# A change to a kernel

A Trainium2 kernel in raw Bass. Each change is traced through the code before it is run; then its result is given, and at the end why.

## The inputs

From the reference program:

~~~python
D_MODEL = 1024
BATCH = 1
SEQ = 256
DEPTH = 1
MIX_WIDTH = D_MODEL
HEAD_DIM = 64
SWA_Q_HEADS = 8
SWA_KV_HEADS = 2
SWA_GROUP = SWA_Q_HEADS // SWA_KV_HEADS
WINDOW = 128
BLOCK = 128
DIFF_HEADS = 4
DIFF_VDIM = 2 * HEAD_DIM
Q_BLOCK = 128
SWA_Q_COLS = SWA_Q_HEADS * HEAD_DIM
SWA_KV_COLS = SWA_KV_HEADS * HEAD_DIM
DIFF_QK_COLS = DIFF_HEADS * 2 * HEAD_DIM
DIFF_V_COLS = DIFF_HEADS * DIFF_VDIM
IN_COLS = SWA_Q_COLS + 2 * SWA_KV_COLS + 2 * DIFF_QK_COLS + DIFF_V_COLS
SWA_OUT = SWA_Q_HEADS * HEAD_DIM
DIFF_OUT = DIFF_HEADS * DIFF_VDIM
MEM_LEN = 256
CROSS_HEADS = 4
CROSS_HEAD_DIM = D_MODEL // CROSS_HEADS
D_FF = 4 * D_MODEL
ROPE_THETA = 10000.0
NORM_EPS = 1e-5
DEPTH_2 = 2
D_FF_2 = 2816
N_EVEN = (DEPTH_2 + 1) // 2
N_ODD = DEPTH_2 // 2
N_ADA = 9
EPS = 1e-6
NEG_INF = -1e30
CONV_WIDTH = 512
CONV_GROUPS = 8
CONV_TAPS = 3
MLA_HEADS = 8
MLA_NOPE = 64
MLA_ROPE = 32
MLA_V = 64
Q_LORA = 256
KV_LORA = 128
HY_IN = 3 * CONV_WIDTH + Q_LORA + KV_LORA + MLA_ROPE
def setup_inputs(seed=0):
    out = dict(first_inputs(seed))
    for name, value in second_inputs(seed + 1).items():
        if name != "x":
            out[name + "_2"] = value
    return out
def setup_inputs(seed=0):
    import zlib
    import numpy as np
    out = dict(_drawn_inputs(seed))
    spreads = {}
    factors = {'g_mix': 3.006,
     'sinks': 7.919,
     'lambda_q1': 3.711,
     'lambda_k2': 8.0,
     'g_diff': 4.324,
     'g_cross': 8.0,
     'g_mem': 8.0,
     'g_mlp': 3.185,
     'g_final': 2.747,
     'norm_g_2': 5.022,
     'final_g_2': 8.43,
     'hy_q_norm_2': 60.353,
     'hy_kv_norm_2': 64.0,
     'nsa_cmp_pe_2': 57.976,
     'nsa_gate_b_2': 64.0,
     'nsa_cmp_w1_2': 3.115}
    for name, (base, spread) in spreads.items():
        noise = np.random.default_rng([zlib.crc32(name.encode()), seed]).standard_normal(out[name].shape)
        drawn = base * np.exp(spread * noise) if base else spread * noise
        out[name] = __import__('jax').numpy.asarray(drawn.astype(out[name].dtype))
    for name, factor in factors.items():
        out[name] = (out[name] * factor).astype(out[name].dtype)
    return out
~~~

## The kernel

This version passes the check below. Parts that the changes do not touch are left out, as marked.

~~~python
import itertools
import math
from contextlib import ExitStack
import numpy as np
import concourse.bass as bass
from concourse import mybir
F32 = mybir.dt.float32
F32R = mybir.dt.float32r
I32 = mybir.dt.int32
ALU = mybir.AluOpType
ACT = mybir.ActivationFunctionType
AX = mybir.AxisListType
P = 128
S = 256
NT = S // P
D = 1024
# ... lines 17 to 30 left out
C1 = 6.28125
C2 = float(np.floor((TWO_PI - C1) * 2.0 ** 21) / 2.0 ** 21)
C3 = TWO_PI - C1 - C2
PI_LOW = 3.1415925
LAM_INIT = 0.8 - 0.6 * math.exp(0.0)
SWA_SCALE = HD ** -0.5
CROSS_SCALE = 256 ** -0.5
MLA_SCALE = 96 ** -0.5
NC = (S - 32) // 16 + 1
# ... lines 40 to 45 stand in the diff
    def add(self, who):
        self.who.append(who)
        return len(self.who) - 1
    def emptied(self, engine, n):
        return sum(engine in w for w in self.who[:n + 1])
def at(j, f):
    if isinstance(j, int):
        return f(j)
    step = f(3) - f(2)
    assert f(4) - f(3) == step
    return f(2) if step == 0 else j * step + (f(2) - 2 * step)
class Plan:
    def __init__(self, A):
        self.A = A
        self.T, self.U = Turns(), Turns()
# ... lines 61 to 127 left out
    def rounds(self, n, who):
        return [self.T.add(w) for w in (who if isinstance(who, (list, tuple)) else [who] * n)]
# ... lines 130 to 134 left out
    def linear(self, w, K, N, dst, name, chunk0=0, side=None, tables=False, flush=None, lhs="a",
# ... lines 136 to 143 left out
        for c0, w_, to in blocks:
            per = kcs if kcs * w_ <= UNIT else 4
            fills = [self.U.add("A") for _ in range(NT)]
# ... lines 147 to 185 left out
    def out_first(self, o, nb, tts=(0, 1)):
# ... lines 187 to 190 left out
        self.stage("out_first", splits=o["splits"] if 0 in tts else [], u=o["u"], nb=nb, bank=o["banks"][nb], tts=tts,
                   k0=o["k0"], taken=o["taken"][nb], left=self.left[o["k0"]:o["k0"] + 4])
    def out_rest(self, o):
# ... lines 194 to 200 left out
        assert all(what == "ada_in" for e in ev for what, _ in e)
# ... lines 202 to 206 left out
    def edge(self, acc, scale=None, shift=None, eps=1e-6, mod=None, rescale=False, last=False):
        st = dict(acc=acc, scale=scale, shift=shift, eps=eps, mod=mod, last=last)
# ... lines 209 to 246 left out
        st["low"] = (acc or {}).get("low")
# ... lines 248 to 250 left out
        st, self.edge_open = self.edge_open, None
        st["turns"].append(self.rounds(2, ["D", "A"]))
        return dict(kind="edge_post", edge=st, splits=self.tick(b - 2, b + 1))
    def norm_stats(self, src, width, scale, shift=None, chunk0=0, eps=1e-6, to="a"):
        n = self.norms
        self.norms += 1
        st = dict(n=n, src=src, width=width, scale=scale, shift=shift, chunk0=chunk0, eps=eps, to=to,
                  turn=len(self.T.who), need=self.last_fill)
# ... lines 259 to 261 left out
        st.update(squares=dict(self.n_squares), rstd=[self.n_rstd - 1, self.n_rstd])
# ... lines 263 to 269 left out
    def norm_turn(self, st, col0=0, width=None, **to):
        st = dict(st, col0=col0, width=width or st["width"], lo0=self.norm_rounds, hi0=self.n_hi, **to)
# ... lines 272 to 281 left out
    def gate(self, layer, m):
# ... lines 283 to 285 left out
        self.stage("gate", last=last, t=self.T.add("A"), need=self.x_ready, n=self.n_gates, layer=layer, m=m)
    def turned(self, kind, n, who, **kw):
        r = self.rounds(n, who)
        self.keys_turned = r
        return self.stage(kind, rounds=r, after=self.last_fill, **kw)
    def o_turn(self, c0, ready, n=None):
        r = self.rounds(2, "AD")
        for c in range(c0, c0 + 4):
            self.left[c] = ("T", r[(c - c0) // 2])
# ... lines 295 to 324 left out
    def ada_out(self, m):
# ... lines 326 to 329 left out
        t = self.T.add("D")
# ... lines 331 to 341 left out
    def ada_start(self):
        layer, b = self.ada_todo.pop(0)
        m = dict(layer=layer, b=b, n=self.ada_n, age=0, scores=len(self.groups), norms=self.norm_seen)
# ... lines 345 to 347 left out
    def mlp(self, kind, w_up, w_down, n, hb, gate, name):
# ... lines 349 to 352 left out
        def up_unit(j, k0, nk):
            rows = up_v[:, k0:k0 + nk, :]
            if kind == "relu2":
                return self.unit(lambda _: rows[:, :, j * hb:(j + 1) * hb], nk, hb)
            both = rows.rearrange("p a (s f) -> p a s f", s=2)
            return self.unit(lambda _: both[:, :, :, j * hb:(j + 1) * hb], nk, 512, 2)
        def down_unit(j, k0, nk):
            k0 += (j - 1) * (hb // P)
            return self.unit(lambda _: down_v[:, k0:k0 + nk, :], nk, D)
# ... lines 362 to 372 left out
        def hid_turn(tt, fills, base):
            t = self.T.add("AD")
            return t, ("hidT", dict(tt=tt, t=t, fill=fills[tt], base=base))
        double = kind == "swiglu"
        for j in range(n):
            e, us = [], {}
            fills = [self.U.add("D"), self.U.add("D")]
# ... lines 380 to 424 left out
    def mlp_tail(self, j, down_unit, downs, t_last, fills, last_base, base, hid_turn):
# ... lines 426 to 447 left out
        for i in range(2):
# ... lines 449 to 453 left out
            t = self.T.add("AD")
            e.append(("hidP", dict(pair=i, t=t, fill=fills[1])))
# ... lines 456 to 467 left out
def make_plan(A):
# ... lines 469 to 486 left out
    def attend_head(which, turned, ahead):
        heads[which] = dict(groups=attention_groups(p, which), ahead=ahead, turned=list(turned))
        p.stage("attend_head", which=which, **heads[which])
    def attend(which, turned, w, gate, nest, k0=0, late=None):
        head = heads.get(which, dict(ahead=0))
        groups = head.get("groups") or attention_groups(p, which)
        out[:] = [dict(p.out_begin(w, gate, k0), half=groups[len(groups) // 2 - 1])]
        p.stage("attend", which=which, turned=turned, groups=groups, nest=attention_turns(p, groups, nest),
                head=which in heads, ahead=head["ahead"], late=late)
    def first_half(n=None):
        return lambda: p.o_turn(0, "U" if n is None else "nsa", out[0]["half"]["fill"] if n is None else n)
# ... lines 498 to 502 left out
    def diff(tt):
        return (lambda: p.stage("diff_sums", tt=tt, fill=p.groups[2 * tt + 1]["fill"]),
                lambda: p.stage("diff_scale", tt=tt))
    def last_fill():
        return p.groups[-1]["fill"]
    def first_end():
        p.o_turn_tiles(0, "U", last_fill())
        p.out_first(out[0], 1, (1,))
    def rest_then_early():
        p.o_turn(4, "U", last_fill())
        p.out_first(out[0], 1)
    late = {}
    def first_head():
        p.turned("qk1", 4, ["A", "D", "A", "D"], rows="diff", roped=2)
        attend_head("first", p.keys_turned, 2)
    def first_rest():
        p.turned("qk1", 3, ["A", "D", "A"], rows="swa", roped=2)
        late[4] = p.keys_turned
    p.linear(A["w_ckv"][0], D, 2 * D, "zc", "w_ckv", side=after_in, lhs="ha", inner={6: first_head})
    attend("first", list(heads["first"]["turned"]), A["w_out"][0], None,
           {0: first_rest, 4: diff(0)[0], 5: diff(0)[1], 6: diff(1)[0], 7: diff_end, 8: early(0), 9: early(1, 0), 10: first_end}, 4, late)
# ... lines 524 to 530 stand in the diff
    acc = p.out_rest(out[0])
    p.wide, p.zc_left = True, (p.groups[-1]["fill"], 0)
    p.edge(acc, ("prm", G_MLP), eps=1e-5)
    acc = p.mlp("relu2", A["w_up"][0], A["w_down"][0], N1, HB1, None, "mlp")
    for layer in range(2):
        p.edge(acc, ("mod", 0), (layer, 0), mod=(layer, 0), rescale=layer == 0)
        acc = p.mlp("swiglu", A["ff_w13_2"][layer, 0], A["ff_w2_2"][layer, 0], N2, HB2, (layer, 2, 0.5), f"ff{layer}0")
        p.edge(acc, ("mod", 1), (layer, 3), mod=(layer, 1))
        if layer == 0:
# ... lines 540 to 543 left out
            def latent_norms():
                turned = []
                for st in latents:
                    p.norm_rows(st)
                    turned.append(p.norm_turn(st))
                for st in turned:
# ... lines 550 to 555 left out
            turned = []
            def turn_q():
                p.turned("q_mla", 4, ["A", "D"] * 2)
                turned.extend(p.keys_turned)
                p.turned("k_mla", 4, ["A", "D"] * 2)
                turned.extend(p.keys_turned)
            def mla_head():
                for i in range(2):
                    p.stage("conv_taps", after=p.last_fill, phase=i)
                attend_head("mla", turned, 2)
# ... lines 566 to 574 left out
            attend("mla", turned, A["hy_w_out_2"][0], (p.n_gates + 1, 1.0),
# ... lines 576 to 578 left out
            p.wide, p.zc_left = True, (p.groups[-1]["fill"], 1)
        else:
            turned, r_cmp = [], []
            def keys():
                p.turned("k_nsa", 2, ["A", "A"])
                turned.extend(p.keys_turned)
            def rows():
                p.turned("w_nsa", 1, ["A"])
                turned.extend(p.keys_turned)
                p.stage("cmp_rows", after=p.last_fill, keys=turned[0])
# ... lines 589 to 598 left out
            def turn_hid():
# ... lines 600 to 602 left out
                p.turned("q_nsa", 2, ["A", "D"], c0=0)
                turned.extend(p.keys_turned)
            late = {16: []}
            def cmp_out(kv):
                r = p.rounds(1, "D")
                p.stage("cmp_out", kv=kv, rounds=r, turned=list(r_cmp))
# ... lines 609 to 612 left out
            def turn_q_rest():
                p.turned("q_nsa", 2, "D", c0=512)
# ... lines 615 to 618 left out
            def finish():
                p.o_turn(0, "nsa", 10)
                early(0)()
            def finish_rest():
                p.o_turn(4, "nsa", 12)
                early(1)()
            attend("nsa", turned, A["nsa_w_out_2"][0], (p.n_gates + 1, 1.0), {0: turn_q_rest, 2: cmp_out_then_gate, 5: lambda: cmp_out(1), 21: finish, 22: finish_rest}, late=late)
# ... lines 626 to 633 left out
def attention_groups(p, which):
    spec = []
    if which == "first":
# ... lines 637 to 640 left out
    elif which == "cross":
        spec = [dict(kind="cross", t=t, h0=h, nh=2) for h in (0, 2) for t in range(NT)]
    elif which == "mla":
        spec = [dict(kind="mla", t=t, h0=h, nh=4) for t in range(NT) for h in (0, 4)]
    else:
        for br in (0, 1):
            spec += [dict(kind="nsa", br=br, t=t, h0=h, nh=4) for t in range(NT) for h in (0, 4, 8, 12)]
        spec += [dict(kind="cmp", t=t, h0=h, nh=8) for h in (0, 8) for t in range(NT)]
    first = len(p.groups)
    for i, g in enumerate(spec):
        g["g"] = first + i
        g["psum"] = g["kind"] in ("swa", "diff", "mla", "cross") or g["kind"] == "nsa" and g["t"] == 1 and (g["br"] == 0 and g["h0"] < 8)
        p.n_taken += not g["psum"]
        g["taken"] = p.n_taken
        g["nk"] = S if g["kind"] == "cross" else (NC if g["kind"] == "cmp" else (g["t"] + 1) * P)
        nkc = 1 if g["kind"] == "cmp" else g["nk"] // P
        heads = {"diff": [0, 2], "cmp": [0, 1]}.get(g["kind"], list(range(g["nh"])))
        g["turn"] = [(h, kc) for h in heads for kc in range(nkc)]
# ... lines 659 to 661 left out
def attention_turns(p, spec, nest):
    inner = {}
    for i in range(len(spec) + 3):
        if 1 <= i <= len(spec):
            g = spec[i - 1]
            n = (len(g["turn"]) + 3) // 4
            g["rounds"] = [p.T.add("A") for k in range(n)]
# ... lines 669 to 671 left out
        if 2 <= i < len(spec) + 2:
            spec[i - 2]["fill"] = p.U.add("D")
# ... lines 674 to 676 left out
def build(nc, A, out):
    p = make_plan(A)
    ctx = ExitStack()
    with ctx:
# ... lines 681 to 694 left out
        with nc.sbuf_tensor("zc", [P, NT, 2048], F32) as zc:
# ... lines 696 to 709 left out
        ident = sb("ident", [P])
# ... lines 711 to 759 left out
        ps = ctx.enter_context(nc.psum_tensor("ps", [P, 8, 512], F32))
        ACC = ps[:, 0:4, :]
        def ubank(n):
            return ps[:, 4 + n % 2, :]
        def tbank(n):
            return ps[:, 6 + n % 2, :]
# ... lines 766 to 773 left out
        u_ready, u_act, u_dve = sem("u_ready"), sem("u_act"), sem("u_dve")
# ... lines 775 to 797 left out
        T, U = p.T, p.U
# ... lines 799 to 802 left out
        def wait_emptied(eng, turns, n, j=0):
            n_ = n(j if isinstance(j, int) else 2)
            for who, s in (("A", t_act if turns is T else u_act), ("D", t_dve if turns is T else u_dve)):
                if who in turns.who[n_]:
                    eng.wait_ge(s, at(j, lambda j: turns.emptied(who, n(j))))
        def wait_free(eng, turns, n, j=0):
            if not isinstance(j, int) or n(j) >= 2:
                wait_emptied(eng, turns, lambda j: n(j) - 2, j)
# ... lines 811 to 836 left out
        def norm_dst(st):
            return {"cq": xn[:, :, 0:256], "ckv": xn[:, :, 256:384]}.get(st["src"], xn[:, :, :])
        zcf = zc[:, :, :].rearrange("p t (a b) -> p (t a) b", b=S)
        kfull = xn[:, :, 0:768]
        third = {"swa": z[:, 0, 768:1792], "diff": z[:, 0, 768:1792], "mla": zc[:, 1, 1024:2048], "cross": z[:, 0, 1024:2048]}
        def probs(g):
            n = g["g"] % 3
            if n == 2 and g.get("second"):
                return gbc[:, :]
            return sp[:, n, :] if n < 2 else third.get(g["kind"], z[:, 0, 0:1024])
# ... lines 847 to 853 left out
        def view(bank, like):
            return bank.rearrange("p (a b) -> p a b", b=like.shape[-1]) if len(like.shape) == 3 else bank
        def wait_src(eng, st, tt):
            if st["src"] == "mem":
                eng.wait_ge(mem_loaded, 16)
            else:
                wait_emptied(eng, U, lambda j: st["need"])
# ... lines 861 to 867 left out
        def transposes(st):
# ... lines 869 to 889 left out
            elif kind == "qk_cross":
# ... lines 891 to 909 left out
            elif kind == "o_T":
                for r in range(len(st["rounds"])):
                    if st.get("tiles"):
# ... lines 913 to 917 left out
        for u, (_, _, _, transfers) in enumerate(p.units):
            count[u % RING] += 16 * transfers
            arrived.append(count[u % RING])
        def o_columns(st, r):
            c0 = st["chunk0"]
            if st.get("tiles"):
                return (slice(None), slice(c0, c0 + 4), slice(r * P, (r + 1) * P)), P
            return (slice(None), slice(c0 + 2 * r, c0 + 2 * r + 2), slice(None)), S
        def words(u):
            _, a, b, _ = p.units[u]
# ... lines 928 to 936 left out
        def wait_hi(act, u):
# ... lines 938 to 940 left out
            if p.slots[u]["zc"]:
                fill, conv = p.slots[u]["zc"]
                act.wait_ge(u_ready, fill + 1)
# ... lines 944 to 969 left out
        def _(sy):
            for tt in range(NT):
                sy.dma_start(x[:, tt], A["x"][0, tt * P:(tt + 1) * P, :]).then_inc(x_loaded[tt], 16)
            for u, (src, a, b, _) in enumerate(p.units):
# ... lines 974 to 995 left out
        def _(pe):
# ... lines 997 to 999 left out
                return pe.matmul(out_ap, hi, wl, start=False, stop=stop)
            def turn(t, items, rows=P):
                wait_free(pe, T, lambda j: t)
                for k, (src, col, kp) in enumerate(items):
                    m = src.shape[-1]
                    last = pe.transpose(tbank(t)[0:m, col:col + kp], src, ident[0:kp, 0:kp])
                last.then_inc(t_ready, 1)
            def use(u, j=0):
                pe.wait_ge(w_lo, at(j, lambda j: u(j) + 1))
# ... lines 1009 to 1014 stand in the diff
                pe.wait_ge(prm_loaded, 16 * N_PRM_DMA)
                pe.wait_ge(consts_set, N_CONST)
                turn(st["rounds"][0], [(prm_rows[0:N_PRM, :], 0, N_PRM)])
                turn(st["rounds"][1], [(ab_rows[0:72, 0, :], 0, 72), (ab_rows[0:72, 1, :], 72, 72),
                                       (pe_rows[0:32, :], 144, 32)])
            def norm_turn(st):
                n, nch, c0 = st["n"], st["width"] // P, st["col0"]
                dst = norm_dst(st)
                def some(r, tt):
                    for k in range(min(2, nch - 2 * r)):
                        last = pe.transpose(tbank(st["rounds"][r])[:, k * S + tt * P:k * S + (tt + 1) * P],
                                            dst[:, tt, (c0 + 2 * r + k) * P:(c0 + 2 * r + k + 1) * P], ident[:, :])
# ... lines 1027 to 1029 left out
                for r in early:
                    wait_free(pe, T, lambda j: st["rounds"][r])
                    some(r, 0)
                pe.wait_ge(xn_dve, st["xn"]["D"])
                for r, t in enumerate(st["rounds"]):
                    if r not in early:
                        wait_free(pe, T, lambda j: t)
                        some(r, 0)
                    some(r, 1).then_inc(t_ready, 1)
            def edge_turns(st, tt):
                for q, (t, who, s) in enumerate(zip(st["turns"][tt], "DA", (xn_dve, xn_act))):
                    pe.wait_ge(s, st["xn"][who][tt])
                    turn(t, [(xn[:, tt, (4 * q + c) * P:(4 * q + c + 1) * P], c * P, P) for c in range(4)])
# ... lines 1043 to 1049 left out
            def wait_left(st, k, tt):
# ... lines 1051 to 1055 left out
                elif kind == "tile":
                    wait_emptied(pe, T, lambda j: n[tt])
# ... lines 1058 to 1061 left out
                elif kind == "T":
                    wait_emptied(pe, T, lambda j: n)
                else:
                    pe.wait_ge(conv_done, n)
            def linear(st):
# ... lines 1067 to 1069 left out
                for b, (n0, w, parts, fills, to, post) in enumerate(st["blocks"]):
# ... lines 1071 to 1073 left out
                    for i, tt in order:
# ... lines 1075 to 1078 left out
                        bank = ubank(fills[tt])
                        if tt == 0:
                            use(lambda j: u)
                        if i == 0:
                            wait_free(pe, U, lambda j: fills[tt])
                        if to == "conv":
                            for c in range(2):
                                cols = slice((2 * tt + c) * P, (2 * tt + c + 1) * P)
                                for k in range(per):
                                    kc = c0 + k0 + k
                                    hi, lo = lhs[kc]
                                    last = three(bank[:, c * S:(c + 1) * S], wv[:, k, cols], wl[:, k, cols],
                                                 hi[:, kc, :], lo[:, kc, :], i == 0 and k == 0 and c == 0,
                                                 end and k == per - 1 and c == 1)
                        else:
                            for k in range(per):
# ... lines 1095 to 1100 left out
                                last = three(bank[:, 0:w], hi[:, kc, tt * P:(tt + 1) * P],
# ... lines 1102 to 1117 left out
            def ada_out(m):
# ... lines 1119 to 1124 left out
                wait_free(pe, T, lambda j: t)
                pe.matmul(tbank(t)[:, 0:32], quad[:, :], asum32[:, :, :].rearrange("p a b -> p (a b)"),
                          start=True, stop=True).then_inc(t_ready, 1)
            def mlp(st):
                hb = st["hb"]
                def body(j):
                    for what, e, get in events(st, j):
                        if what == "hidT":
                            tt = e["tt"]
                            wait_emptied(pe, U, lambda j: e["fill"])
                            turn(e["t"], [(hid(tt)[:, c * P:(c + 1) * P], c * P, P) for c in range(hb // P)])
                        elif what == "hidP":
                            wait_emptied(pe, U, lambda j: e["fill"])
                            turn(e["t"], [(hid(tt)[:, (2 * e["pair"] + c) * P:(2 * e["pair"] + c + 1) * P], c * S + tt * P, P)
                                          for c in range(2) for tt in range(NT)])
                        elif what == "up":
                            use(lambda j: e["u"])
                            wv, wl = [t.rearrange("p (a b) -> p a b", b=512) for t in (hi_of(e["u"]), lo_of(e["u"]))]
                            for tt in e["tts"]:
                                if e["k0"] == 0:
                                    wait_free(pe, U, lambda j: e["fills"][tt])
                                for c in e["cs"]:
# ... lines 1147 to 1150 left out
                                    last = three(ubank(e["fills"][tt]), aT[:, kc, tt * P:(tt + 1) * P],
# ... lines 1152 to 1157 left out
                        elif what == "down":
                            use(lambda j: e["u"])
                            wait_emptied(pe, T, lambda j: e["t"])
# ... lines 1161 to 1173 left out
                            if e["free"] == "w":
                                last.then_inc(w_used, 1)
                        elif what == "edge_turn":
                            if not e["edge"]["last"]:
                                edge_turns(e["edge"], 0)
                        elif what == "ada_out":
                            ada_out(e)
                        elif what == "stage":
                            handle(e)
# ... lines 1183 to 1188 stand in the diff
                    pe.wait_ge(packed, 1)
                elif kind == "o_T":
                    if st["ready"] == "nsa":
                        pe.wait_ge(o_stored, st["n"])
                    elif st["ready"] == "U":
                        wait_emptied(pe, U, lambda j: st["n"])
                else:
                    wait_emptied(pe, U, lambda j: st["after"])
                for r, (t, items) in enumerate(zip(st["rounds"], transposes(st)[0])):
                    if kind == "o_T" and st["ready"] == "diff":
                        pe.wait_ge(dn_done, r + 1)
                    turn(t, items)
            def wait_taken(n):
                if p.groups[n]["psum"]:
                    pe.wait_ge(p_ready, n + 1)
                else:
# ... lines 1205 to 1210 stand in the diff
                    pe.wait_ge(masks_set, 3)
                if st["which"] == "nsa":
                    pe.wait_ge(kz_zero, 1)
                def scores(i):
                    g = gs[i]
                    for t in (st.get("late") or {}).get(i, ()):
                        wait_emptied(pe, T, lambda j: t)
                    n = g["g"]
                    if n >= 2:
# ... lines 1220 to 1228 left out
                    else:
                        sv = sbank(n).rearrange("p (h k) -> p h k", k=S)
                        if kind == "cross":
# ... lines 1232 to 1258 left out
                def turn_probs(g):
# ... lines 1260 to 1264 left out
                    for r, t in enumerate(g["rounds"]):
                        items = []
                        for k, (h, kc) in enumerate(g["turn"][4 * r:4 * r + 4]):
# ... lines 1268 to 1272 left out
                        turn(t, items)
                def values(g):
                    n, t, h0, kind, f = g["g"], g["t"], g["h0"], g["kind"], g["fill"]
                    for tr in g["rounds"]:
                        wait_emptied(pe, T, lambda j: tr)
                    wait_free(pe, U, lambda j: f)
                    o = ubank(f)
# ... lines 1280 to 1285 left out
                    heads = [h for h, kc in g["turn"] if kc == 0]
                    for i, h in enumerate(heads):
# ... lines 1288 to 1291 left out
                        elif kind == "cross":
# ... lines 1293 to 1296 left out
                            dv, v0, zt = HD, D + 256 * (1 + g["br"]) + P + HD * (h0 // 8), z
                        for kc in range(g["nkc"]):
                            last = pe.matmul(o[:, i * dv:(i + 1) * dv], pT[:, n % 2, i * g["nkc"] + kc, :],
                                             zt[:, kc, v0:v0 + dv], start=kc == 0, stop=kc == g["nkc"] - 1)
                    last.then_inc(u_ready, 1)
                if not st.get("head"):
                    scores(0)
                if st["kind"] == "attend_head":
                    scores(1)
# ... lines 1306 to 1315 stand in the diff
            def out_part(u, bank, tt, k0, left, start, stop, edge=None):
                use(lambda j: u)
                wv, wl = [t.rearrange("p (a b) -> p a b", b=512) for t in (hi_of(u), lo_of(u))]
                for k in range(4):
                    if edge and k == 2:
                        edge_turns(edge, 0)
                    if left:
                        wait_left(left, k, tt)
                    last = three(ACC[:, bank + tt, :], aT[:, k0 + k, tt * P:(tt + 1) * P],
                                 aTl[:, k0 + k, tt * P:(tt + 1) * P], wv[:, k], wl[:, k], start and k == 0, stop and k == 3)
                return last
            def out_first(st):
                wait_taken(st["taken"])
                for tt in st["tts"]:
                    last = out_part(st["u"], st["bank"], tt, st["k0"], st, True, False)
# ... lines 1331 to 1341 left out
            def cmp_hid(st):
                for kv, (u, t) in enumerate(zip(st["units"], st["rounds"])):
                    pe.wait_ge(cmp_rlo, kv + 1)
                    use(lambda j: u)
                    wait_free(pe, T, lambda j: t)
                    wv, wl = [t.rearrange("p (a b) -> p a b", a=16) for t in (hi_of(u), lo_of(u))]
                    for c in range(16):
                        last = three(tbank(t)[0:32, 0:P], R[kv][:, c, :], Rl[kv][:, c, :], wv[:, c], wl[:, c],
                                     c == 0, c == 15)
                    last.then_inc(t_ready, 1)
            def cmp_turn(st):
                for kv, t in enumerate(st["rounds"]):
                    wait_emptied(pe, T, lambda j: st["hid"][kv])
                    turn(t, [(hid_rows[0:32, kv, :], 0, 32)])
            def cmp_out(st):
                kv = st["kv"]
                for t in st["rounds"]:
                    wait_emptied(pe, T, lambda j: st["turned"][kv])
                    wait_free(pe, T, lambda j: t)
                    if kv == 0:
                        last = pe.matmul(tbank(t)[:, 0:2 * NC], w2s[:, 0, :], hidc[:, 0, 0:2 * NC], start=True, stop=True)
                    else:
                        for g in range(2):
                            last = pe.matmul(tbank(t)[0:NC, g * HD:(g + 1) * HD], hidc[:, 1, g * NC:(g + 1) * NC],
                                             w2s[:, 1, 0:HD], start=True, stop=True)
                    last.then_inc(t_ready, 1)
            def gate(st):
                pe.wait_ge(t_dve, T.emptied("D", st["last"]))
                turn(st["t"], [(mod[:, st["layer"], 8 * st["m"]:8 * st["m"] + 8], 0, P)])
            table = dict(params=params, edge=edge, edge_post=edge_post, gate=gate, norm_turn=norm_turn, linear=linear, mlp=mlp, qk1=turns_of, qk_cross=turns_of,
# ... lines 1372 to 1376 left out
        def _(act):
# ... lines 1378 to 1420 left out
            def edge_columns(st, tt):
                t0, t1 = st["turns"][tt]
                def chunk(c):
                    return edge_chunk(st, tmp[:, 1, c * P:(c + 1) * P], 4 + c, tbank(t1)[:, c * P:(c + 1) * P])
# ... lines 1425 to 1436 left out
                wait_emptied(act, T, lambda j: t0)
# ... lines 1438 to 1440 left out
                act.wait_ge(t_act, T.emptied("A", t1))
                edge_high(4, 4, tt)
            def edge(st):
                late, b = st.get("late", []), st.get("b")
# ... lines 1445 to 1474 left out
            def tables():
                act.wait_ge(ang_ready, 1)
                act.activation(trig[:, :, :, :], ang[:, :, :, :], ACT.Sin).then_inc(trig_ready, 1)
                for to, src in ((ident_r[:, :], ident[:, :]), (causal_r[:, :], causal[:, P:S]), (band_r[:, :], band[:, :])):
# ... lines 1479 to 1481 left out
            def norm_stats(st):
                n, src, dst = st["n"], src_of(st), norm_dst(st)
                wait_src(act, st, 0)
                if st["turn"] > 2:
                    act.wait_ge(t_ready, st["turn"])
# ... lines 1487 to 1491 left out
            def norm_split(st):
                w = st["width"]
                for r, t in enumerate(st["rounds"]):
                    m = min(2, w // P - 2 * r)
                    wait_emptied(act, T, lambda j: t)
# ... lines 1497 to 1509 left out
            def ada_load(m):
                if m["scores"]:
                    act.wait_ge(s_ready, m["scores"])
# ... lines 1513 to 1520 left out
            def linear(st):
                for n0, w, parts, fills, to, post in st["blocks"]:
                    if post:
                        handle(post)
                    for part in parts:
# ... lines 1526 to 1528 left out
                        for tt in range(NT if part["end"] else 0):
# ... lines 1530 to 1533 left out
                            bank = ubank(fills[tt])[:, 0:w]
                            if to == "conv":
                                c = n0 // P + 2 * tt
                                dst, bank = zcf[:, c:c + 2, :], bank.rearrange("p (a b) -> p a b", b=S)
# ... lines 1538 to 1542 left out
                            act.activation(dst, bank, ACT.Copy).then_inc(u_act, 1)
# ... lines 1544 to 1555 left out
            def mlp(st):
                nk = st["hb"] // P
                def body(j):
                    for what, e, get in events(st, j):
# ... lines 1560 to 1562 left out
                        if what == "hidT":
                            act.wait_ge(t_ready, e["t"] + 1)
                            act.activation(hT[:, e["base"]:e["base"] + nk, e["tt"] * P:(e["tt"] + 1) * P],
                                           tbank(e["t"])[:, 0:nk * P].rearrange("p (a b) -> p a b", b=P),
                                           ACT.Copy).then_inc(t_act, 1)
                        elif what == "hidP":
                            act.wait_ge(t_ready, e["t"] + 1)
                            act.activation(hT[:, 2 * e["pair"]:2 * e["pair"] + 2, :].rearrange("p a b -> p (a b)"),
                                           tbank(e["t"]), ACT.Copy).then_inc(t_act, 1)
                        elif what == "up" and e["k0"] + e["cs"][-1] == KC - 1:
                            for tt in e["tts"]:
                                act.wait_ge(u_ready, e["fills"][tt] + 1)
                                if j > 0:
                                    act.wait_ge(u_dve, U.emptied("D", e["fills"][tt] - 2))
                                bank = ubank(e["fills"][tt])
                                if st["mlp"] == "relu2":
                                    act.activation(part(tt), bank, ACT.Relu).then_inc(r_ready, 1)
                                else:
                                    act.activation(part(tt)[:, 0:HB2], bank[:, 0:HB2], ACT.Silu).then_inc(r_ready, 1)
# ... lines 1582 to 1590 left out
            def turns_of(st):
                for t, dst in zip(st["rounds"], transposes(st)[1]):
                    if "A" in T.who[t]:
                        act.wait_ge(t_ready, t + 1)
                        for i, (to, r0, n, c0, c1) in enumerate(dst):
                            ins = act.activation(to, view(tbank(t)[r0:r0 + n, c0:c1], to), ACT.Copy)
                        ins.then_inc(t_act, 1)
            def o_T(st):
                if st["ready"] == "diff":
                    act.wait_ge(gdiff_ready, 1)
                for r, t in enumerate(st["rounds"]):
                    to, b = o_columns(st, r)
                    act.wait_ge(t_ready, t + 1)
                    act.activation(aT[to], tbank(t).rearrange("p (a b) -> p a b", b=b), ACT.Copy,
                                   scale=gdiff[:, 0:1] if st["ready"] == "diff" else 1.0).then_inc(t_act, 1)
            def exps(g):
# ... lines 1607 to 1613 left out
                scale = {"cross": CROSS_SCALE, "mla": MLA_SCALE}.get(kind, SWA_SCALE)
# ... lines 1615 to 1622 left out
            def probs_out(g):
                for r, t in enumerate(g["rounds"]):
                    m = len(g["turn"][4 * r:4 * r + 4])
                    act.wait_ge(t_ready, t + 1)
                    act.activation(pT[:, g["g"] % 2, 4 * r:4 * r + m, :].rearrange("p a b -> p (a b)"),
                                   tbank(t)[:, 0:m * P], ACT.Copy).then_inc(t_act, 1)
            def attend(st):
                gs = st["groups"]
                act.wait_ge(t_ready, st["turned"][-1] + 1)
                if st["kind"] == "attend_head":
                    for g in gs[0:st["ahead"]]:
                        exps(g)
                    return
                for i in range(len(gs) + 3):
                    if st["ahead"] <= i < len(gs):
                        exps(gs[i])
                    if 1 <= i <= len(gs):
                        g = gs[i - 1]
                        if i >= 3:
                            act.wait_ge(u_ready, gs[i - 3]["fill"] + 1)
                        probs_out(g)
                    for inner in st["nest"].get(i, ()):
# ... lines 1645 to 1656 left out
            def cmp_rows(st):
                wait_emptied(act, T, lambda j: st["keys"])
# ... lines 1659 to 1666 left out
            def cmp_hid(st):
                for kv, t in enumerate(st["rounds"]):
                    split_hi(act, st["splits"][kv])
                    act.wait_ge(t_ready, t + 1)
                    act.activation(hid_rows[0:32, kv, :], tbank(t)[0:32, 0:P], ACT.Silu).then_inc(t_act, 1)
            def cmp_turn(st):
                for kv, t in enumerate(st["rounds"]):
                    act.wait_ge(t_ready, t + 1)
                    act.activation(hidc[:, kv, :], tbank(t)[:, 0:32], ACT.Copy).then_inc(t_act, 1)
                act.activation(dsk[:, 0, 1, 0:1], dsk[:, 0, 0, 0:1], ACT.Exp)
            def gate(st):
# ... lines 1678 to 1680 left out
                act.activation(grow[0:8, :], tbank(st["t"])[0:8, 0:P], ACT.Copy).then_inc(t_act, 1)
            table = dict(edge=edge, edge_post=edge_post, gate=gate, norm_stats=norm_stats, norm_rows=norm_rows, norm_split=norm_split,
                         linear=linear, mlp=mlp, qk1=turns_of, qk_cross=turns_of,
# ... lines 1684 to 1689 left out
        def _(dve):
# ... lines 1691 to 1698 left out
            def params(st):
                r0, r1 = st["rounds"]
                dve.wait_ge(t_ready, r0 + 1)
                dve.tensor_copy(prm[:, :], tbank(r0)[:, 0:N_PRM]).then_inc(t_dve, 1)
                dve.wait_ge(t_ready, r1 + 1)
                dve.tensor_copy(prm2[:, :], tbank(r1)[:, 0:176]).then_inc(t_dve, 1)
# ... lines 1705 to 1744 left out
            def edge_q0(st, tt):
# ... lines 1746 to 1749 left out
                for c in range(4):
                    scale, shift = edge_args(st, c)
                    args = (scale, None, ALU.mult) if shift is None else (scale, shift, ALU.mult, ALU.add)
                    ins = dve.tensor_scalar(tmp[:, 0, c * P:(c + 1) * P], tbank(t)[:, c * P:(c + 1) * P], *args)
# ... lines 1754 to 1771 left out
            def edge(st):
# ... lines 1773 to 1775 left out
                if st["mod"]:
                    layer, k = st["mod"]
                    dve.wait_ge(t_dve, T.emptied("D", st["mod_last"]))
# ... lines 1779 to 1789 left out
                low, ahead = st["low"]["splits"][st["low"]["skip"]:], st["low"].get("ahead")
# ... lines 1791 to 1794 left out
                half = st["low"].get("half")
# ... lines 1796 to 1848 left out
            def norm_stats(st):
                n, src, dst = st["n"], src_of(st), norm_dst(st)
                wait_src(dve, st, 1)
                if st["turn"] > 2:
                    dve.wait_ge(t_ready, st["turn"])
# ... lines 1854 to 1859 left out
            def norm_split(st):
# ... lines 1861 to 1873 left out
                for r, t in enumerate(st["rounds"]):
# ... lines 1875 to 1878 left out
                    for c in range(m):
                        k = 2 * r + c
                        k += st["col0"]
                        ins = dve.tensor_scalar(tmp[:, (st["lo0"] + r) % 2, c * S:(c + 1) * S],
                                                tbank(t)[:, c * S:(c + 1) * S], prm[:, i + k:i + k + 1], None, ALU.mult)
# ... lines 1884 to 1938 left out
            def ada_out(m):
# ... lines 1940 to 1943 left out
                for q in range(4):
                    to = slice(32 * q, 32 * q + 32)
                    ins = dve.tensor_tensor(mod[to, m["layer"], c:c + 8], tbank(m["t"])[to, q:32:4],
                                            prm2[to, c + 72 * m["layer"]:c + 72 * m["layer"] + 8], ALU.add)
                ins.then_inc(t_dve, 1)
            def linear(st):
                jobs = []
                if st["side"] is not None:
                    dve.wait_ge(trig_ready, 1)
                    wait_emptied(dve, U, lambda j: st["side"])
# ... lines 1954 to 1976 left out
            def mlp(st):
                nk = st["hb"] // P
                def body(j):
                    for what, e, get in events(st, j):
                        if what in ("up", "down") and not e.get("later"):
                            split_lo(dve, e["splits"])
                        if what == "hidT":
                            to, k0 = slice(e["tt"] * P, (e["tt"] + 1) * P), e["base"]
                            dve.wait_ge(t_act, T.emptied("A", e["t"]))
                            dve.tensor_tensor(hTl[:, k0:k0 + nk, to], tbank(e["t"])[:, 0:nk * P].rearrange("p (a b) -> p a b", b=P),
                                              hT[:, k0:k0 + nk, to].bitcast(F32), ALU.subtract).then_inc(t_dve, 1)
                        elif what == "hidP":
                            hi, lo = [t[:, 2 * e["pair"]:2 * e["pair"] + 2, :].rearrange("p a b -> p (a b)") for t in (hT, hTl)]
                            dve.wait_ge(t_act, T.emptied("A", e["t"]))
                            dve.tensor_tensor(lo, tbank(e["t"]), hi.bitcast(F32), ALU.subtract).then_inc(t_dve, 1)
                        elif what == "up" and e["k0"] + e["cs"][-1] == KC - 1:
                            for tt in e["tts"]:
                                dve.wait_ge(r_ready, st["r0"] + NT * j + tt + 1)
                                bank = ubank(e["fills"][tt])
                                if st["mlp"] == "relu2":
                                    ins = dve.scalar_tensor_tensor(hid(tt), bank, 0.0, part(tt), ALU.max, ALU.mult)
                                else:
                                    ins = dve.tensor_tensor(hid(tt)[:, 0:HB2], bank[:, HB2:2 * HB2],
# ... lines 2000 to 2013 left out
            def turns_of(st):
                for t, dst in zip(st["rounds"], transposes(st)[1]):
                    if "D" in T.who[t]:
# ... lines 2017 to 2020 left out
            def o_T(st):
                for r, t in enumerate(st["rounds"]):
                    to, b = o_columns(st, r)
                    bank = tbank(t).rearrange("p (a b) -> p a b", b=b)
                    dve.wait_ge(t_act, T.emptied("A", t))
# ... lines 2026 to 2100 left out
            def o_out(g):
# ... lines 2102 to 2105 left out
                if kind == "diff":
                    dve.tensor_copy(xn[:, t, 512 + P * h0:512 + P * h0 + S], ubank(f)[:, 0:S]).then_inc(u_dve, 1)
# ... lines 2108 to 2111 left out
                bank = ubank(f)[:, 0:nh * dv].rearrange("p (h d) -> p h d", d=dv)
# ... lines 2113 to 2118 left out
                if to is not o:
                    dve.wait_ge(u_dve, U.emptied("D", f))
                    dve.tensor_tensor(o, o, to, ALU.add).then_inc(o_stored, 1)
            def attend(st):
                gs = st["groups"]
                dve.wait_ge(t_ready, st["turned"][-1] + 1)
# ... lines 2125 to 2128 left out
                for i in range(len(gs) + 3):
# ... lines 2130 to 2133 left out
                    if 1 <= i <= len(gs):
                        g = gs[i - 1]
                        if i >= 4:
                            dve.wait_ge(u_dve, U.emptied("D", gs[i - 4]["fill"]))
# ... lines 2138 to 2146 left out
            def diff_sums(st):
                tt = st["tt"]
                od = xn[:, tt, 512:D]
                dve.wait_ge(u_dve, U.emptied("D", st["fill"]))
# ... lines 2151 to 2159 left out
            def conv_taps(st):
                wait_emptied(dve, U, lambda j: st["after"] - 1)
                wait_emptied(dve, U, lambda j: st["after"])
# ... lines 2163 to 2176 left out
            def conv(st):
                wait_emptied(dve, U, lambda j: st["after"] - 1)
                wait_emptied(dve, U, lambda j: st["after"])
# ... lines 2180 to 2182 left out
            def mla_pack(st):
                wait_emptied(dve, U, lambda j: st["after"])
# ... lines 2185 to 2200 left out
            def cmp_rows(st):
                wait_emptied(dve, U, lambda j: st["after"])
                dve.tensor_tensor(gates[:, :, :], z[:, :, 1792:1840], gateb[:, :].unsqueeze(1).broadcast_to([P, NT, 48]),
                                  ALU.add).then_inc(gl_ready, 1)
                wait_emptied(dve, T, lambda j: st["keys"])
# ... lines 2206 to 2223 left out
            def cmp_out(st):
                kv = st["kv"]
                for t in st["rounds"]:
                    bank = tbank(t)
# ... lines 2228 to 2252 left out
        def _(pool):
# ... lines 2254 to 2354 left out
            def gate(st):
                scr = gate_rows[st["n"] - 1]
                pool.wait_ge(t_act, T.emptied("A", st["t"]))
# ... lines 2358 to 2414 left out
    A = {name: nc.dram_tensor("in_" + name, a.shape, mybir.dt.from_np(a.dtype), kind="ExternalInput").ap()
         for name, a in arrays.items()}
# ... lines 2417 to 2420 left out
~~~

## The check

Each version is built for the chip and then run in the instruction-level simulator with its race detector on. The run must end, and the outputs must be finite and agree with the reference within bounds. A version can fail by a data race, a semaphore race, a deadlock, NaN or inf, wrong values, a read of memory that it has not written, or a refusal by the build. The simulator fills memory that was never written with NaN and refuses most reads of bytes that still belong to an earlier tile.

## Change 1, to the kernel above

~~~diff
--- before.py
+++ after.py
@@ -40,6 +40,8 @@
 G_MIX, G_CROSS, G_MEM, G_MLP, NORM_G, C_COL, Q_NORM, KV_NORM, CONV_W = 0, 8, 16, 24, 32, 80, 88, 90, 91
 G_DIFF = CONV_W + 12
 N_PRM = G_DIFF + 1
+BUSY = {("cross", "scores", 0): 4, ("nsa", "scores", 2): 6, ("nsa", "values", 0): 6, ("nsa", "values", 5): 10,
+        ("nsa", "values", 17): 3, ("nsa", "turn", 18): 5, ("nsa", "values", 18): 3, ("nsa", "turn", 19): 3, ("nsa", "values", 19): 3}
 class Turns:
     def __init__(self):
         self.who = []
@@ -524,7 +526,7 @@
     p.ada_until(6)
     p.edge(p.out_rest(out[0]), ("prm", G_CROSS), eps=1e-5)
     p.linear(A["w_cq"][0], D, D, "z", "w_cq", flush=3)
-    p.turned("qk_cross", 8, ["A", "D"] * 4)
+    p.turned("qk_cross", 8, ["A", "D"] * 4, busy=8)
     attend("cross", list(p.keys_turned), A["w_co"][0], None, {4: first_half(), 5: early(0), 6: rest_then_early})
     p.ada_every = (4,4)
     p.ada_until(65)
@@ -1009,6 +1011,9 @@
             def warm(n):
                 for _ in range(n):
                     pe.matmul(ps[:, 0, 0:P], ident[:, :], ident[:, :], start=True, stop=True)
+            def keep_busy(bank, n):
+                for _ in range(n):
+                    pe.matmul(bank[:, 0:P], ident[:, :], ident[:, :], start=True, stop=True)
             def params(st):
                 pe.wait_ge(consts_set, 2)
                 warm(20)
@@ -1183,6 +1188,9 @@
                 run_steps(pe, st, body)
             def turns_of(st):
                 kind = st["kind"]
+                if st.get("busy"):
+                    wait_free(pe, T, lambda j: st["rounds"][0])
+                    keep_busy(tbank(st["rounds"][0]), st["busy"])
                 if kind == "qk1":
                     pe.wait_ge(z_roped, 2)
                 elif kind in ("q_mla", "k_mla"):
@@ -1205,6 +1213,16 @@
                     pe.wait_ge(s_taken, p.groups[n]["taken"])
             def attend(st):
                 gs = st["groups"]
+                def busy(place, i):
+                    n = BUSY.get((st["which"], place, i))
+                    if n and place == "turn":
+                        wait_free(pe, T, lambda j: gs[i]["rounds"][0])
+                        keep_busy(tbank(gs[i]["rounds"][0]), n)
+                    elif n:
+                        f = gs[i if place == "values" else 0]["fill"]
+                        wait_free(pe, U, lambda j: f)
+                        keep_busy(ubank(f), n)
+                busy("scores", 0)
                 for t in st["turned"]:
                     wait_emptied(pe, T, lambda j: t)
                 if st["which"] == "first":
@@ -1306,10 +1324,14 @@
                     return
                 for i in range(len(gs) + 3):
                     if i + 1 < len(gs) and not (i == 0 and st["head"]):
+                        if i:
+                            busy("scores", i + 1)
                         scores(i + 1)
                     if 2 <= i < len(gs) + 2:
+                        busy("values", i - 2)
                         values(gs[i - 2])
                     if 1 <= i <= len(gs):
+                        busy("turn", i - 1)
                         turn_probs(gs[i - 1])
                     for inner in st["nest"].get(i, ()):
                         handle(inner)
~~~

### Trace

1. The hunks, in order.
   - Hunk 1 adds the constant table `BUSY`, keyed by (which, place, index). It holds 9 entries, for "cross" and "nsa" only.
   - Hunk 2 passes `busy=8` to the `qk_cross` stage as one more keyword.
   - Hunk 3 adds `keep_busy(bank, n)`: n matmuls of `ident` by `ident` into `bank[:, 0:P]`, with no increment.
   - Hunk 4, in PE's `turns_of`, waits for the bank of `rounds[0]` to be free and fills time in `tbank(rounds[0])` (bank 6 or 7).
   - Hunk 5, in PE's `attend`, defines `busy(place, i)` and calls it before the `turned` waits. It touches `tbank` or `ubank` (banks 4 to 7).
   - Hunk 6 calls it before `scores(i + 1)`, `values(gs[i - 2])` and `turn_probs(gs[i - 1])`.
   - No semaphore is added, no increment is added, and no SBUF is allocated.

2. Legality of the added matmul. `bank` is `ps[:, k, :]` with 512 fp32 columns, and the output is `bank[:, 0:128]`: 512 bytes inside one bank of 2 KiB, fp32, written by TensorE. Both operands are `ident[:, :]`, declared `sb("ident", [P])`, so the shapes are [128, 128] by [128, 128]. The existing `warm` issues the identical form into `ps[:, 0, 0:P]`. Each added matmul has `start=True, stop=True`. Nothing is out of bounds.

3. Is `ident` written before these reads? The PE `params` stage waits `pe.wait_ge(consts_set, 2)` before `warm(20)` and later `pe.wait_ge(consts_set, N_CONST)`. Every transpose since then has read `ident[0:kp, 0:kp]`. The added sites come after `params` on the same PE stream, so the data is there and finite. A later overwrite of `ident` would also break every following transpose, such as those of `turn_probs`.

4. Does `busy=8` reach the PE code? `turned` ends in `self.stage(kind, rounds=r, after=self.last_fill, **kw)`, the same path that carries `rows=` and `roped=`. PE reads it with `st.get("busy")`. The ACT `turns_of` reads only `rounds` and the transposes' destinations, as do the DVE lines that are printed. The body of `stage` is left out; the keyword takes the same path as the others.

5. Hunk 4 by numbers. Let `rounds[0]` be t. `wait_free(pe, T, lambda j: t)` has an integer j = 0, so it waits until round t-2 is emptied: `t_act >= T.emptied("A", t-2)` and/or `t_dve >= T.emptied("D", t-2)`, by whoever `who[t-2]` names. `tbank(t)` is bank 6 + t % 2, whose previous owner is exactly t-2, because t-1 sits in the other bank. Can ACT or DVE still be reading that bank? The emptying increments are attached to the reading instruction itself, as in `ins.then_inc(t_act, 1)`. The Trainium skill's PSUM page says that an increment attached to the engine instruction fires on its completion. So the reader has finished and no bank collision is possible there. Eight matmuls follow, and then `turn(t, items)` writes the same bank.

6. Could the moved wait in hunk 4 hang? Before the change PE waited for `st["after"]` to be emptied and then, inside `turn`, for t-2 to be emptied. PE now meets the t-2 wait first. Between the two places stand only waits; no PE instruction that another engine needs lies between them. Round t-2 was issued earlier by PE, and before the change PE met the same t-2 wait with only waits in between, so its emptying depends on nothing that PE still owes. Two waits that must both hold before the first transpose may be taken in either order.

7. Do the dummy results get read? The transposes of round t follow on the same engine, and `last.then_inc(t_ready, 1)` comes on the last of them. The TensorE page says matmuls start and complete in program order, so an ACT that sees `t_ready >= t + 1` also sees the dummies finished. Readers take the columns that the items wrote, and those were overwritten. Dummies raise no semaphore, so the counts behind `t_ready` and `u_ready` keep their values.

8. Could the dummies' written-bits spoil accumulation? A dummy sets bits on columns 0 to 127 of its bank. In the `values` loop each head's first matmul carries `start=kc == 0`, which clears the bank's bits and overwrites, and its remaining chunk adds onto that. Heads run one after another, so a later head's clear cannot hit an open group. After `tbank` dummies come fp32 transposes by `turn`, which overwrite their columns; `turn` already reuses banks holding set bits from earlier rounds. The sums do not change.

9. The `attend` keys. Cross has 4 groups; the key ("cross", "scores", 0) is met by `busy("scores", 0)` at the top. Nsa has 2·2·4 = 16 groups plus 4 cmp groups, 20 in all, so indices 17, 18 and 19 exist. Each group has `rounds` and `fill` from `attention_turns` at plan time. For `attend_head` the `which` is "first" or "mla", and `BUSY.get` returns None, so `fill` is not touched.

10. Cross, scores 0: f = `gs[0]["fill"]`, and the wait is for fill f-2. This moves a wait well ahead of `scores(0)`, `scores(1)` and `turn_probs(gs[0])`. Does emptying f-2 need any of those? In the plan, `linear` for `w_cq` comes just before, its fills are `U.add("A")`, and no nest entry stands before index 4. So f-1 and f-2 are that linear's last two fills. The `qk_cross` stage has already passed `wait_emptied(pe, U, lambda j: st["after"])` for the last fill. The f-2 count was thus already reached and PE does not stall.
    The bank `ubank(f)` is next written by `values(gs[0])`, and its previous reader is finished.

11. Nsa, scores 2: met at i = 1, with f again group 0's fill. PE writes `ubank(f)` 6 times, then at i = 2 again for ("values", 0), then runs `values(gs[0])`. The nest entry at 0 is `turn_q_rest`, issued before; there is no entry at 1. If left-out lines add fills there, their numbers precede f and the wait on f-2 covers the bank's last owner. Fill f-2 was issued earlier by PE, and its reader drains work preceding the group. Does its emptying need `turn_probs(gs[0])`, which comes after this wait? That round carries group 0's probabilities, whose product is fill f, not f-2. No cycle forms.

12. Nsa, a middle trip and the tail. At i = 7, `busy("values", 5)` waits for the fill two before group 5's, which is group 3's if the nest adds none, and DVE reads it in `o_out`. The same `wait_free(pe, U, lambda j: f)` stands in `values` a few lines on, after waits on `rounds` only. At i = 19 come ("values", 17) and then ("turn", 18): `wait_free` on `gs[18]["rounds"][0]`, the same wait that the first `turn` in `turn_probs` makes. Lines at the head of `turn_probs` are left out; the calls around them show waits and item lists. At i = 20 and i = 21 the last keys do the same, with `finish` handled only after `values` of its trip.

13. Two TensorE writes into one bank from different row tiles are a hazard that the PSUM page names. A dummy takes all 128 rows of the array, so it overlaps the row group of any following narrow matmul. They are not disjoint row tiles running side by side, and MATMULs run in program order.

14. Weighing. No suspicion led to a failure. The riskiest access is the early write to `ubank(gs[0]["fill"])` at cross scores 0, since it runs far ahead of the real fill. `wait_free(pe, U, lambda j: f)` closes it, with f-2 already emptied under the `qk_cross` wait. The dummies only occupy banks the PE was about to own, and the real writes overwrite what is read. The forecast is that the version passes.

Verdict before the run: it passes the check (chance of passing: 94 in 100).

### Result

The version passed the check. It also gave the right result on a Trainium2 chip.

## Why change 1 passed

A near version failed with a data race:

~~~text
PsumBankConflict: PSUM bank conflict (core 0): DVE READ(ps) and the earlier PE WRITE(ps) both use PSUM bank 5, partitions 0-31, and nothing orders them: the earlier instruction is PE instruction #5699 and engine DVE is only synchronized with PE instructions through #5694.
Prior Instruction I-7569 :  PE Matmult out=[dt.float32@ps_set+2560:[[4096, 128], [1, 128]]] in=[dt.float32@ident_set:[[128, 128], [1, 128]], dt.float32@ident_set:[[128, 128], [1, 128]]] start_tensor_calc=True stop_tensor_calc=True tile_size=(128, 128) tile_position=(0, 0) 
[cut]
~~~

From that version to this one:

~~~diff
--- before.py
+++ after.py
@@ -1216,6 +1216,9 @@
                 def busy(place, i):
                     n = BUSY.get((st["which"], place, i))
-                    if n:
-                        f = gs[i if place != "turn" else i - 1]["fill"] if place != "scores" else gs[0]["fill"]
+                    if n and place == "turn":
+                        wait_free(pe, T, lambda j: gs[i]["rounds"][0])
+                        keep_busy(tbank(gs[i]["rounds"][0]), n)
+                    elif n:
+                        f = gs[i if place == "values" else 0]["fill"]
                         wait_free(pe, U, lambda j: f)
                         keep_busy(ubank(f), n)
~~~

The place where this could most easily have broken is the filler before `turn_probs`. When ("turn", 18) is met, `values(gs[17])` has just been issued and its `u_ready` increment lets DVE read `ubank(gs[17]["fill"])`. The filler must therefore stay out of that bank.

This version writes `keep_busy(tbank(gs[i]["rounds"][0]), n)` after `wait_free(pe, T, lambda j: gs[i]["rounds"][0])`. The bank's last owner, two rounds earlier, is then emptied, and the next `t_ready` increment follows the real transposes.

The near version took `gs[i if place != "turn" else i - 1]["fill"]`, which for 18 is group 17's fill. Its `wait_free` covered only the fill two earlier, so nothing held PE back from the bank DVE was reading. The message agrees. It reports an `ident` by `ident` matmul at `ps_set+2560`, which is 5 × 512, hence bank 5. DVE is synchronized only through #5694, while the write is #5699. The message does not name the group; ("turn", 18) or ("turn", 19) is likely.

For "values" and "scores" the fill has not yet been produced by PE, so waiting for fill f-2 is enough. The deciding rule comes from the message, and the Trainium skill's PSUM page agrees: two engines must not use one bank and quadrant unordered.

The trace in hindsight. The forecast was right. Step 12 decided it: the "turn" filler waits for `gs[18]["rounds"][0]`, as the first `turn` in `turn_probs` does. Steps 5 and 7 supply why the bank is free and why no dummy result is read. The counts hold on recount: 9 keys in `BUSY`, 16 + 4 = 20 nsa groups, 15 compressed keys. Steps 4, 11 and 12 touched left-out lines (the body of `stage`, possible nest fills, the head of `turn_probs`) and said so; the run settles those doubts. Step 14 ranked cross scores 0 as riskiest, whereas the near version broke with a filler in a bank whose fill was already produced.

To carry over. When filler matmuls are added to a shared PSUM bank, check that the bank's next real owner is still to be written by PE and that the wait covers its last reader. A free-wait for fill f no longer protects the bank once fill f's own result has been signalled.
